# Two-layer adaLN transformer: latent attention with cache, then gated spatial MLP

A Trainium2 kernel in Tile, and a series of changes to it. Each change is traced through the code, then its result is given.

The kernel modulates five 128-token tiles with shift, scale and gate columns from `w_mod`, runs eight attention heads over 768 keys in all (128 for the prompt tile, 640 for each sample tile), then a gated MLP with spatial mixing and a final norm. SBUF holds some small tiles and two large ones, `arR` and `arF`, cut by hand into regions and rings; most operands are split into a high and a low part and multiplied by `mm3`. PSUM is one 4096-column tile, `arP`, from which `dtile` hands out four 1024-column views in rotation. TensorE fills these views, ScalarE and VectorE empty them, and the sync queue moves weights, activations and the DRAM scratch tensors. Tile derives the ordering from each instruction's reads and writes in code order.

## The inputs

The reference program's inputs, by name, type and shape:

~~~text
x_prompt: float32 [1, 128, 1024]
x_sample: float32 [1, 512, 1024]
cache_ckv: float32 [1, 1, 128, 256]
cache_kpe: float32 [1, 1, 128, 64]
c: float32 [1, 1024]
c_ctx: float32 [1024]
norm_g: float32 [2, 1024]
w_mod: float32 [2, 1024, 3072]
b_mod: float32 [2, 3072]
attn_w_in: float32 [1, 1024, 1856]
attn_q_norm_g: float32 [1, 512]
attn_kv_norm_g: float32 [1, 256]
attn_w_uq: float32 [1, 512, 1536]
attn_w_ukv: float32 [1, 256, 2048]
attn_w_o: float32 [1, 1024, 1024]
mlp_w_in: float32 [1, 1024, 6144]
mlp_v_norm_g: float32 [1, 2048]
mlp_v_norm_b: float32 [1, 2048]
mlp_w_s: float32 [1, 8, 128, 128]
mlp_b_s: float32 [1, 8, 128]
mlp_w_o: float32 [1, 2048, 1024]
final_norm_g: float32 [1024]
~~~

## The kernel

This version passes the check below.

~~~python
import numpy as np
import concourse.bass as bass
import concourse.tile as tile
from concourse import mybir
from concourse.masks import make_identity
F32 = mybir.dt.float32
F32R = mybir.dt.float32r
AF = mybir.ActivationFunctionType
ALU = mybir.AluOpType
AX = mybir.AxisListType
P = 128
D = 1024
KD = D // P
NT = 5
TOK = NT * P
NKEY = TOK + P
HEADS = 8
SCALE = 192.0 ** -0.5
EPS = 1e-6
WHOLE = (set(range(8)), set())
TCOLS = 832
R_N = 36864
R_HT = 0
R_W = 10240
R_G = 25600
R_X = 35840
R_V = 0
R_KT = 3072
R_QT = 4608
R_QR = 5888
PT_SLOTS = [7168, 8192, 9216, 22528, 23552, 24576]
R_CQ = 25600
R_CKV = 30720
R_KR = 33792
R_T = 25600
R_VL = 32000
R_WS = [24576, 34560]
F_N = 15616
F_X = 0
F_Y = 5120
F_MOD = 10496
F_RAW = 11520
C_BMOD = 0
C_NG = 48
C_VG = 64
C_VB = 80
C_QG = 96
C_C = 100
C_N = 116
class Ring:
    def __init__(self, lo, hi):
        self.lo, self.hi, self.pos = lo, hi, lo
    def take(self, n):
        if self.pos + n > self.hi:
            self.pos = self.lo
        a = self.pos
        self.pos += n
        return a
def body(tc, nc, i, o):
    from contextlib import ExitStack
    with ExitStack() as ctx:
        sb = ctx.enter_context(tc.tile_pool(name="sb", bufs=1))
        ps = ctx.enter_context(
            tc.tile_pool(name="ps", bufs=1, space=bass.MemoryType.PSUM)
        )
        dr = ctx.enter_context(
            tc.tile_pool(name="dr", bufs=1, space=bass.MemoryType.DRAM)
        )
        _program(tc, nc, i, o, sb, ps, dr)
def _program(tc, nc, i, o, sb, ps, dr):
    arR = sb.tile([P, R_N], F32R, name="arR")[:]
    arF = sb.tile([P, F_N], F32, name="arF")[:]
    ident = sb.tile([P, P], F32, name="ident")[:]
    cst = sb.tile([P, C_N], F32, name="cst")[:]
    silc = sb.tile([P, 16], F32, name="silc")[:]
    s4f = sb.tile([P, 8, 4], F32, name="s4f")[:]
    modc = sb.tile([P, 2, 24, 2], F32, name="modc")[:]
    acol = sb.tile([P, 2, 8, 2], F32, name="acol")[:]
    st = sb.tile([P, 96], F32, name="st")[:]
    cmb = sb.tile([4, 2], F32, name="cmb")[:]
    ones = sb.tile([P, 1], F32, name="ones")[:]
    gco = sb.tile([P, 16], F32, name="gco")[:]
    gro = sb.tile([16, P], F32, name="gro")[:]
    nhalf = sb.tile([P, 1], F32, name="nhalf")[:]
    d_gate = dr.tile([2, 2, 8, P], F32, name="d_gate")
    d_v = dr.tile([NT, P, 2048], F32, name="d_v")
    d_x1 = dr.tile([NT, P, D], F32, name="d_x1")
    d_rs = dr.tile([8, P], F32, name="d_rs")
    def R(a, n):
        return arR[:, a : a + n]
    def F(a, n):
        return arF[:, a : a + n]
    def R3(at, cnt, **kw):
        return arR[:, at : at + cnt].rearrange("p (a b) -> p a b", **kw)
    def F3(at, cnt, **kw):
        return arF[:, at : at + cnt].rearrange("p (a b) -> p a b", **kw)
    arP = ps.tile([P, 4096], F32, name="arP")[:]
    turn = [0]
    def dtile(name):
        a = turn[0] % 4 * 1024
        turn[0] += 1
        return arP[:, a : a + 1024]
    V, S, T, G = nc.vector, nc.scalar, nc.tensor, nc.gpsimd
    def split(h, l, x):
        S.copy(h, x)
        V.tensor_tensor(l, x, h.bitcast(F32), ALU.subtract)
    def mm3(out, a, b, start, stop):
        T.matmul(out, a[0], b[0], start=start, stop=False)
        T.matmul(out, a[0], b[1], start=False, stop=False)
        T.matmul(out, a[1], b[0], start=False, stop=stop)
    def rstd(out, ss, n):
        V.tensor_scalar(out, ss, 1.0 / n, EPS, ALU.mult, ALU.add)
        G.tensor_tensor(out, out, nhalf, ALU.pow)
    scol = [0]
    def col(n=1):
        if scol[0] + n > 96:
            scol[0] = 0
        a = scol[0]
        scol[0] += n
        return st[:, a : a + n]
    cr = F(F_MOD, P)
    nc.sync.dma_start(
        arF[C_C : C_C + 8, F_MOD : F_MOD + P],
        i["c"].rearrange("a (k p) -> (a k) p", p=P),
    )
    nc.sync.dma_start(
        arF[C_C + 8 : C_C + 16, F_MOD : F_MOD + P],
        i["c_ctx"].rearrange("(k p) -> k p", p=P),
    )
    x_src = [i["x_prompt"][0]] + [
        i["x_sample"][0, t * P : (t + 1) * P, :] for t in range(4)
    ]
    for name, at, n in (
        ("b_mod", C_BMOD, 48),
        ("norm_g", C_NG, 16),
        ("mlp_v_norm_g", C_VG, 16),
        ("mlp_v_norm_b", C_VB, 16),
        ("attn_q_norm_g", C_QG, 4),
    ):
        nc.sync.dma_start(
            arF[at : at + n, F_MOD : F_MOD + P],
            i[name].rearrange("a (k p) -> (a k) p", p=P),
        )
    make_identity(nc, ident)
    V.memset(nhalf, -0.5)
    V.memset(ones, 1.0)
    V.tensor_tensor(cmb, ident[0:4, 0:2], ident[0:4, 2:4], ALU.add)
    for t in range(NT):
        nc.sync.dma_start(F(F_X + t * D, D), x_src[t])
    pc = dtile("pc")
    T.transpose(pc[:, :C_N], cr[:C_N], ident[:C_N, :C_N])
    V.tensor_copy(cst, pc[:, :C_N])
    cc = cst[:, C_C : C_C + 16]
    th = col(16)
    S.activation(th, cc, AF.Tanh, scale=0.5)
    V.scalar_tensor_tensor(silc, th, 1.0, cc, ALU.add, ALU.mult)
    V.tensor_scalar(silc, silc, 0.5, None, ALU.mult)
    s4 = R(R_X, 32).rearrange("p (k c) -> p k c", c=4)
    silk = silc.rearrange("p (c k) -> p k c", c=2)
    split(s4[:, :, 0:2], s4[:, :, 2:4], silk)
    V.memset(s4f, 0.0)
    V.tensor_copy(s4f[:, :, 0:2], silk)
    raw = Ring(F_MOD + P, F_N)
    wst = Ring(R_G, R_G + 4 * 2048)
    def wmod(layer, c0, n, k0, nk):
        return i["w_mod"][layer, k0 * P : (k0 + nk) * P, c0 : c0 + n].rearrange(
            "(k p) n -> p k n", p=P
        )
    def mod_half(hf, whole):
        pm = dtile(f"pm{hf}")
        for kk in range(4):
            for part in range(2):
                a = raw.take(1024)
                nc.sync.dma_start(
                    F3(a, 1024, a=2),
                    wmod(0, part * D + hf * 512, 512, 2 * kk, 2),
                )
                out = pm[:4, part * 512 : (part + 1) * 512]
                if 2 * kk + part in whole:
                    for j in range(2):
                        T.matmul(
                            out,
                            s4f[:, 2 * kk + j, :],
                            F(a + j * 512, 512),
                            start=(kk == 0 and j == 0),
                            stop=(kk == 3 and j == 1),
                        )
                    continue
                w = wst.take(2048)
                split(R(w, 1024), R(w + 1024, 1024), F(a, 1024))
                for j in range(2):
                    for hl in range(2):
                        T.matmul(
                            out,
                            s4[:, 2 * kk + j, :],
                            R(w + hl * 1024 + j * 512, 512),
                            start=(kk == 0 and j == 0 and hl == 0),
                            stop=(kk == 3 and j == 1 and hl == 1),
                        )
        return pm
    def mod_cols(hf, pm):
        rows = arF[:4, F_X : F_X + 1024]
        V.tensor_copy(rows[:, :512], pm[:4, :512])
        S.copy(rows[:, 512:], pm[:4, 512:])
        pt = dtile(f"pmt{hf}")
        for b in range(8):
            T.matmul(
                pt[:, 2 * b : 2 * b + 2],
                rows[:, b * P : (b + 1) * P],
                cmb,
                start=True,
                stop=True,
            )
        for part in range(2):
            k0 = part * 8 + hf * 4
            V.tensor_tensor(
                modc[:, 0, k0 : k0 + 4, :],
                pt[:, part * 8 : part * 8 + 8].rearrange("p (k c) -> p k c", c=2),
                cst[:, C_BMOD + k0 : C_BMOD + k0 + 4]
                .unsqueeze(2)
                .to_broadcast([P, 4, 2]),
                ALU.add,
            )
        gain_cols(0, hf * 4, 4)
    def gain_cols(layer, k0, n):
        V.scalar_tensor_tensor(
            acol[:, layer, k0 : k0 + n, :],
            modc[:, layer, 8 + k0 : 8 + k0 + n, :],
            1.0,
            cst[:, C_NG + layer * 8 + k0 : C_NG + layer * 8 + k0 + n]
            .unsqueeze(2)
            .to_broadcast([P, n, 2]),
            ALU.add,
            ALU.mult,
        )
    xnT = F3(F_Y, 5120, a=KD)
    for t in range(NT):
        x = F(F_X + t * D, D)
        ss = col()
        S.activation(F(F_Y + t * D, D), x, AF.Square, accum_out=ss)
        r = col()
        rstd(r, ss, D)
        V.tensor_scalar(x, x, r, None, ALU.mult)
    for t in range(NT):
        x = F(F_X + t * D, D)
        pt = dtile(f"pxt{t}")
        for k in range(KD):
            T.transpose(pt[:, k * P : (k + 1) * P], x[:, k * P : (k + 1) * P], ident)
        V.tensor_copy(
            xnT[:, :, t * P : (t + 1) * P], pt.rearrange("p (k n) -> p k n", n=P)
        )
    def hT(k):
        a = R_HT + k * 1280
        return R(a, 640), R(a + 640, 640)
    def h_half(hf):
        for k in range(4 * hf, 4 * hf + 4):
            h = xnT[:, k, :]
            for c, sl in ((1, slice(0, P)), (0, slice(P, TOK))):
                V.tensor_scalar(
                    h[:, sl],
                    h[:, sl],
                    acol[:, 0, k, c : c + 1],
                    modc[:, 0, k, c : c + 1],
                    ALU.mult,
                    ALU.add,
                )
            H, L = hT(k)
            split(H, L, h)
    ring = Ring(R_W, R_G)
    wtok = []
    def load_tok(k):
        a = raw.take(TCOLS)
        nc.sync.dma_start(F(a, TCOLS), i["attn_w_in"][0, k * P : (k + 1) * P, :TCOLS])
        w = ring.take(2 * TCOLS)
        split(R(w, TCOLS), R(w + TCOLS, TCOLS), F(a, TCOLS))
        wtok.append((R(w, TCOLS), R(w + TCOLS, TCOLS)))
    ptok = {}
    def tok_mm(t, ks):
        if t not in ptok:
            ptok[t] = dtile(f"ptok{t}")
        p = ptok[t]
        for k in ks:
            H, L = hT(k)
            a = [z[:, t * P : (t + 1) * P] for z in (H, L)]
            for pa, pb in ((0, 0), (0, 1), (1, 0)):
                for n0, n1 in ((0, 512), (512, TCOLS)):
                    T.matmul(
                        p[:, n0:n1],
                        a[pa],
                        wtok[k][pb][:, n0:n1],
                        start=(k == 0 and pa == 0 and pb == 0),
                        stop=(k == KD - 1 and pa == 1),
                    )
    cqT = R3(R_CQ, 2560, a=4), R3(R_CQ + 2560, 2560, a=4)
    ckvT = R3(R_CKV, 1536, a=2), R3(R_CKV + 1536, 1536, a=2)
    KR = R(R_KR, NKEY), R(R_KR + NKEY, NKEY)
    COS = F(F_Y + 4352, 512)
    SIN = F(F_Y + 4864, 512)
    RT = [F(F_Y + 2816 + j * 512, 512) for j in range(3)]
    kvg = F(F_Y + 2560, 256)
    def tok_norm(t):
        p = ptok[t]
        tmp = F(F_Y + (t % 2) * 896, 896)
        ss = col(2)
        S.activation(tmp[:, :512], p[:, :512], AF.Square, accum_out=ss[:, 0:1])
        S.activation(tmp[:, 512:768], p[:, 512:768], AF.Square, accum_out=ss[:, 1:2])
        r = col(2)
        V.tensor_scalar(r[:, 0:1], ss[:, 0:1], 1.0 / 512, EPS, ALU.mult, ALU.add)
        V.tensor_scalar(r[:, 1:2], ss[:, 1:2], 1.0 / 256, EPS, ALU.mult, ALU.add)
        G.tensor_tensor(r, r, nhalf.to_broadcast([P, 2]), ALU.pow)
        S.activation(tmp[:, :512], p[:, :512], AF.Identity, scale=r[:, 0:1])
        V.scalar_tensor_tensor(
            tmp[:, 512:768], p[:, 512:768], r[:, 1:2], kvg, ALU.mult, ALU.mult
        )
        V.tensor_copy(
            tmp[:, 768:896].rearrange("p (a b) -> p a b", a=2),
            p[:, 768:832].unsqueeze(1).to_broadcast([P, 2, 64]),
        )
        if t == 0:
            nc.sync.dma_start(o["new_ckv"][0, 0], tmp[:, 512:768])
            nc.sync.dma_start(o["new_kpe"][0, 0], tmp[:, 768:832])
    def tok_turn(t):
        tmp = F(F_Y + (t % 2) * 896, 896)
        pt = dtile(f"ptt{t}")
        for j in range(7):
            T.transpose(pt[:, j * P : (j + 1) * P], tmp[:, j * P : (j + 1) * P], ident)
        c0 = t * P
        k0 = 0 if t == 0 else c0 + P
        split(
            cqT[0][:, :, c0 : c0 + P],
            cqT[1][:, :, c0 : c0 + P],
            pt[:, :512].rearrange("p (k n) -> p k n", n=P),
        )
        split(
            ckvT[0][:, :, k0 : k0 + P],
            ckvT[1][:, :, k0 : k0 + P],
            pt[:, 512:768].rearrange("p (k n) -> p k n", n=P),
        )
        if t == 0:
            split(KR[0][:, :P], KR[1][:, :P], pt[:, 768:896])
        else:
            V.tensor_copy(RT[0][:, (t - 1) * P : t * P], pt[:, 768:896])
    def cache_load():
        tmp = F(F_Y + 1792, 384)
        nc.sync.dma_start(tmp[:, :256], i["cache_ckv"][0, 0])
        nc.sync.dma_start(tmp[:, 256:320], i["cache_kpe"][0, 0])
        V.tensor_copy(tmp[:, 320:384], tmp[:, 256:320])
    def cache_turn():
        tmp = F(F_Y + 1792, 384)
        pt = dtile("pcache")
        for j in range(3):
            T.transpose(pt[:, j * P : (j + 1) * P], tmp[:, j * P : (j + 1) * P], ident)
        split(
            ckvT[0][:, :, P : 2 * P],
            ckvT[1][:, :, P : 2 * P],
            pt[:, :256].rearrange("p (k n) -> p k n", n=P),
        )
        split(KR[0][:, P : 2 * P], KR[1][:, P : 2 * P], pt[:, 256:384])
    SWAP = [(j + 16) % 32 for j in range(32)]
    def rope(x, y, z):
        V.stream_shuffle(y, x, SWAP)
        V.tensor_tensor(z, x, COS, ALU.mult)
        V.tensor_tensor(y, y, SIN, ALU.mult)
        V.tensor_tensor(z, z, y, ALU.add)
    zT = F3(F_X, 5120, a=HEADS)
    def z_tile(f):
        a = raw.take(1024)
        c0 = TCOLS + f * P
        nc.sync.dma_start(
            F3(a, 1024, a=KD),
            i["attn_w_in"][0, :, c0 : c0 + P].rearrange("(k p) n -> p k n", p=P),
        )
        w = ring.take(2048)
        split(R(w, 1024), R(w + 1024, 1024), F(a, 1024))
        pz = dtile(f"pz{f}")
        for k in range(KD):
            H, L = hT(k)
            wk = [R(w + hl * 1024 + k * P, P) for hl in range(2)]
            for n in range(2):
                mm3(
                    pz[:, n * 512 : n * 512 + 320],
                    wk,
                    (H[:, n * 320 : (n + 1) * 320], L[:, n * 320 : (n + 1) * 320]),
                    k == 0,
                    k == KD - 1,
                )
        pz2 = pz.rearrange("p (a b) -> p a b", a=2)[:, :, :320]
        z2 = zT[:, f, :].rearrange("p (a b) -> p a b", a=2)
        S.activation(z2, pz2, AF.Tanh, scale=0.5)
        V.scalar_tensor_tensor(z2, z2, 1.0, pz2, ALU.add, ALU.mult)
    def mod_sum(layer, n, at):
        acc = F3(at, 1024, a=2)
        for kk in range(4):
            a = raw.take(1024)
            nc.sync.dma_start(F3(a, 1024, a=2), wmod(layer, n * 512, 512, 2 * kk, 2))
            for j in range(2):
                k = 2 * kk + j
                w = F(a + j * 512, 512)
                for c in range(2):
                    sc = silc[:, c * 8 + k : c * 8 + k + 1]
                    if k == 0:
                        V.tensor_scalar(acc[:, c, :], w, sc, None, ALU.mult)
                    else:
                        V.scalar_tensor_tensor(
                            acc[:, c, :], w, sc, acc[:, c, :], ALU.mult, ALU.add
                        )
    def mod_fin(layer, n, at):
        acc = F3(at, 1024, a=2)
        pm = dtile(f"pmu{layer}_{n}")
        for j in range(4):
            for c in range(2):
                T.matmul(
                    pm[:, 2 * j + c : 2 * j + c + 1],
                    acc[:, c, j * P : (j + 1) * P],
                    ones,
                    start=True,
                    stop=True,
                )
        b0 = C_BMOD + layer * 24 + n * 4
        V.tensor_tensor(
            modc[:, layer, n * 4 : n * 4 + 4, :],
            pm[:, :8].rearrange("p (k c) -> p k c", c=2),
            cst[:, b0 : b0 + 4].unsqueeze(2).to_broadcast([P, 4, 2]),
            ALU.add,
        )
        if n == 3:
            gain_cols(layer, 0, 8)
        if n == 5:
            V.tensor_copy(
                gco.rearrange("p (c k) -> p c k", c=2),
                modc[:, layer, 16:24, :].rearrange("p k c -> p c k"),
            )
    def gate_rows(layer):
        pg = dtile(f"pg{layer}")
        T.transpose(pg[:16, :P], gco, ident)
        V.tensor_copy(gro, pg[:16, :P])
        nc.sync.dma_start(d_gate[layer].rearrange("c k p -> (c k) p"), gro)
    mod_cols(0, mod_half(0, WHOLE[0]))
    h_half(0)
    for k in range(4):
        load_tok(k)
    pm = mod_half(1, WHOLE[1])
    for t in range(3):
        tok_mm(t, range(4))
    mod_cols(1, pm)
    h_half(1)
    for k in range(4, 8):
        load_tok(k)
    nc.sync.dma_start(kvg, i["attn_kv_norm_g"].partition_broadcast(P)[:, 0, :])
    for t in range(NT):
        tok_mm(t, range(4, 8) if t < 3 else range(8))
        tok_norm(t)
        if t:
            tok_turn(t - 1)
    raw = Ring(F_RAW, F_N)
    nc.sync.dma_start(COS, i["cos_t"])
    nc.sync.dma_start(SIN, i["sin_t"])
    cache_load()
    sums = [(0, 4), (0, 5), (1, 0), (1, 1), (1, 2), (1, 3)]
    accs = [F_MOD, F_Y]
    for f in range(HEADS):
        z_tile(f)
        if f == 0:
            tok_turn(4)
            cache_turn()
            rope(RT[0], RT[1], RT[2])
            split(KR[0][:, 2 * P :], KR[1][:, 2 * P :], RT[2])
        if f in (1, 4):
            mod_sum(*sums[f // 3], accs[f // 3])
        if f in (4, 7):
            mod_fin(*sums[f // 3 - 1], accs[f // 3 - 1])
    ring.hi = PT_SLOTS[3]
    ring.pos = R_W
    KT = R(R_KT, NKEY), R(R_KT + NKEY, NKEY)
    QT = R(R_QT, TOK), R(R_QT + TOK, TOK)
    QR = [R(R_QR + j * TOK, TOK) for j in range(2)]
    VT = [
        (R(R_V + kt * 512, 256), R(R_V + kt * 512 + 256, 256)) for kt in range(6)
    ]
    PT = [(R(a, 512), R(a + 512, 512)) for a in PT_SLOTS]
    PR = [F(F_Y + q * TOK, TOK) for q in range(4)] + [F(F_Y + 2560, P)]
    wuq = {}
    wukv = {}
    def load_pair(pr):
        w = ring.take(3072)
        for kk in range(2):
            a = raw.take(768)
            nc.sync.dma_start(
                F3(a, 768, a=2),
                i["attn_w_uq"][
                    0, 2 * kk * P : (2 * kk + 2) * P, pr * 384 : (pr + 1) * 384
                ].rearrange("(k p) n -> p k n", p=P),
            )
            for j in range(2):
                k = 2 * kk + j
                x = F(a + j * 384, 384)
                x = x.rearrange("p (e n) -> p e n", e=2)
                g = cst[:, C_QG + k : C_QG + k + 1]
                for c0, at, n in ((0, 0, P), (P, 256, 64)):
                    H = R3(w + k * 384 + at, 2 * n, a=2)
                    L = R3(w + 1536 + k * 384 + at, 2 * n, a=2)
                    xx = x[:, :, c0 : c0 + n]
                    S.activation(H, xx, AF.Identity, scale=g)
                    V.scalar_tensor_tensor(
                        L, xx, g, H.bitcast(F32), ALU.mult, ALU.subtract
                    )
        wuq[pr] = [
            (R(w + k * 384, 384), R(w + 1536 + k * 384, 384)) for k in range(4)
        ]
        w = ring.take(2048)
        a = raw.take(1024)
        nc.sync.dma_start(
            F3(a, 1024, a=2),
            i["attn_w_ukv"][0, :, pr * 512 : (pr + 1) * 512].rearrange(
                "(k p) n -> p k n", p=P
            ),
        )
        split(R(w, 1024), R(w + 1024, 1024), F(a, 1024))
        wukv[pr] = [(R(w + k * 512, 512), R(w + 1024 + k * 512, 512)) for k in range(2)]
    def q_proj(h):
        pr, e = divmod(h, 2)
        p = dtile(f"pq{h}")
        for k in range(4):
            a = [z[:, e * P : (e + 1) * P] for z in wuq[pr][k]]
            for n in range(2):
                sl = slice(n * 320, (n + 1) * 320)
                mm3(
                    p[:, n * 512 : n * 512 + 320],
                    a,
                    (cqT[0][:, k, sl], cqT[1][:, k, sl]),
                    k == 0,
                    k == 3,
                )
        split(
            QT[0].rearrange("p (a b) -> p a b", a=2),
            QT[1].rearrange("p (a b) -> p a b", a=2),
            p.rearrange("p (a b) -> p a b", a=2)[:, :, :320],
        )
    def k_proj(h):
        pr, e = divmod(h, 2)
        p = dtile(f"pk{h}")
        for k in range(2):
            a = [z[:, e * 256 : e * 256 + P] for z in wukv[pr][k]]
            for n in range(2):
                sl = slice(n * 384, (n + 1) * 384)
                mm3(
                    p[:, n * 512 : n * 512 + 384],
                    a,
                    (ckvT[0][:, k, sl], ckvT[1][:, k, sl]),
                    k == 0,
                    k == 1,
                )
        split(
            KT[0].rearrange("p (a b) -> p a b", a=2),
            KT[1].rearrange("p (a b) -> p a b", a=2),
            p.rearrange("p (a b) -> p a b", a=2)[:, :, :384],
        )
    def qr_proj(pr):
        p = dtile(f"pqr{pr}")
        for k in range(4):
            a = [z[:, 256:384] for z in wuq[pr][k]]
            for c0, n0, n in ((0, 0, 384), (384, 512, 256)):
                mm3(
                    p[:, n0 : n0 + n],
                    a,
                    (cqT[0][:, k, c0 : c0 + n], cqT[1][:, k, c0 : c0 + n]),
                    k == 0,
                    k == 3,
                )
        x0 = RT[0].rearrange("p (a b) -> p a b", a=2)
        S.copy(x0[:, 0, :], p[:, P:384])
        S.copy(x0[:, 1, :], p[:, 512:768])
        rope(RT[0], RT[1], RT[2])
        for e in range(2):
            hi = slice(64 * e, 64 * e + 64)
            lo = slice(64 - 64 * e, 128 - 64 * e)
            for src, sl in ((p[:, :P], slice(0, P)), (RT[2], slice(P, TOK))):
                H = QR[e][hi, sl]
                S.copy(H, src[hi])
                V.tensor_tensor(
                    QR[e][lo, sl], src[hi], H.bitcast(F32), ALU.subtract
                )
    def v_proj(pr):
        for k0, nk in ((0, 4), (4, 2)):
            p = dtile(f"pv{pr}_{k0}")
            for kt in range(k0, k0 + nk):
                out = p[:, (kt - k0) * 256 : (kt - k0 + 1) * 256]
                for k in range(2):
                    b = [
                        z.rearrange("p (e n) -> p e n", e=2)[:, :, P:]
                        for z in wukv[pr][k]
                    ]
                    a = [z[:, k, kt * P : (kt + 1) * P] for z in ckvT]
                    mm3(out, a, b, k == 0, k == 1)
            dst = R3(R_V + k0 * 512, nk * 512, a=nk)
            split(
                dst[:, :, :256],
                dst[:, :, 256:],
                p[:, : nk * 256].rearrange("p (a b) -> p a b", a=nk),
            )
    def score_tile(h, q):
        e = h % 2
        p = dtile(f"psc{h}_{q}")
        qs = slice(q * P, (q + 1) * P)
        spans = [(0, 0, 256)] if q == 0 else [(P, 0, 320), (P + 320, 512, 320)]
        for a, b, s0, s1 in (
            (QT[0], KT[0], True, False),
            (QT[0], KT[1], False, False),
            (QT[1], KT[0], False, False),
            (QR[e], KR[0], False, False),
            (QR[e], KR[1], False, True),
        ):
            for c0, n0, n in spans:
                T.matmul(
                    p[:, n0 : n0 + n], a[:, qs], b[:, c0 : c0 + n], start=s0, stop=s1
                )
        if q == 0:
            sc = p[:, :P]
            pr = PR[4]
            pv = pr
        else:
            sc = p.rearrange("p (a b) -> p a b", a=2)[:, :, :320]
            pr = PR[q - 1]
            pv = pr.rearrange("p (a b) -> p a b", a=2)
        c = col(3)
        V.tensor_reduce(
            c[:, 0:1], sc, AX.X if q == 0 else AX.XY, ALU.max
        )
        V.tensor_scalar(c[:, 0:1], c[:, 0:1], -SCALE, None, ALU.mult)
        S.activation(
            pv, sc, AF.Exp, bias=c[:, 0:1], scale=SCALE, accum_out=c[:, 1:2]
        )
        V.reciprocal(c[:, 2:3], c[:, 1:2])
        S.activation(pr, pr, AF.Identity, scale=c[:, 2:3])
    def pt_head(h):
        for k0, nk in ((0, 2), (2, 2), (4, 1)):
            p = dtile(f"ppt{h}_{k0}")
            for kt in range(k0, k0 + nk):
                for q in range(4):
                    at = (kt - k0) * 512 + q * P
                    T.transpose(
                        p[:, at : at + P], PR[q][:, kt * P : (kt + 1) * P], ident
                    )
            if nk == 1:
                T.transpose(p[:, 512:640], PR[4], ident)
                split(PT[5][0][:, :P], PT[5][1][:, :P], p[:, 512:640])
            for kt in range(k0, k0 + nk):
                split(PT[kt][0], PT[kt][1], p[:, (kt - k0) * 512 : (kt - k0) * 512 + 512])
    def o_head(h):
        e = h % 2
        vs = slice(e * P, (e + 1) * P)
        po = dtile(f"po{h}")
        for kt in range(5):
            mm3(
                po[:, :512],
                [z[:, vs] for z in VT[kt + 1]],
                PT[kt],
                kt == 0,
                kt == 4,
            )
        mm3(
            po[:, 512:640],
            [z[:, vs] for z in VT[0]],
            [z[:, :P] for z in PT[5]],
            True,
            True,
        )
        for sl, src in ((slice(P, TOK), po[:, :512]), (slice(0, P), po[:, 512:640])):
            V.scalar_tensor_tensor(
                zT[:, h, sl], src, 0.5, zT[:, h, sl], ALU.mult, ALU.mult
            )
    load_pair(0)
    q_proj(0)
    k_proj(0)
    qr_proj(0)
    v_proj(0)
    load_pair(1)
    gT = [(R(R_G + h * 1280, TOK), R(R_G + h * 1280 + 640, TOK)) for h in range(HEADS)]
    WO = [20480, 10240, 12288, 14336, 16384, 18432, 22528, None]
    wo = []
    for h in range(HEADS):
        for q in (1, 2, 3, 4, 0):
            score_tile(h, q)
        if h < HEADS - 1:
            q_proj(h + 1)
        pt_head(h)
        if h < HEADS - 1:
            k_proj(h + 1)
            if h % 2 == 1:
                qr_proj((h + 1) // 2)
        o_head(h)
        if h % 2 == 1 and h < HEADS - 1:
            v_proj((h + 1) // 2)
            if h < HEADS - 3:
                load_pair((h + 3) // 2)
        if h == 0:
            gate_rows(0)
        if h in (0, 2, 4, 6):
            mod_sum(*sums[2 + h // 2], F_MOD)
        if h in (1, 3, 5, 7):
            mod_fin(*sums[2 + h // 2], F_MOD)
    for h in range(HEADS):
        split(gT[h][0], gT[h][1], zT[:, h, :])
    for k in range(HEADS):
        a = raw.take(1024)
        nc.sync.dma_start(F(a, 1024), i["attn_w_o"][0, k * P : (k + 1) * P, :])
        if k < 7:
            H, L = R(WO[k], 1024), R(WO[k] + 1024, 1024)
        else:
            H, L = R(24576, 1024), R(R_X, 1024)
        split(H, L, F(a, 1024))
        wo.append((H, L))
    gbc = F3(F_X, 2048, a=2)
    def load_gate(layer, dst):
        nc.sync.dma_start(
            dst,
            d_gate[layer].rearrange("c k p -> c (k p)").partition_broadcast(P),
        )
    load_gate(0, gbc)
    pwo = {}
    def o_mm(t):
        p = pwo[t] = dtile(f"pwo{t}")
        ts_ = slice(t * P, (t + 1) * P)
        for k in range(HEADS):
            a = [z[:, ts_] for z in gT[k]]
            for n in range(2):
                ns = slice(n * 512, (n + 1) * 512)
                mm3(p[:, ns], a, [z[:, ns] for z in wo[k]], k == 0, k == HEADS - 1)
    def o_norm(t):
        c = 1 if t == 0 else 0
        x = F(F_Y + (t % 3) * D, D)
        nc.sync.dma_start(x, x_src[t])
        p = pwo[t]
        xn = F(F_Y + 3 * D, D)
        V.tensor_tensor(xn, p, gbc[:, c, :], ALU.mult)
        V.tensor_tensor(x, x, xn, ALU.add)
        nc.sync.dma_start(d_x1[t], x)
        ss = col()
        S.activation(xn, x, AF.Square, accum_out=ss)
        r = col()
        rstd(r, ss, D)
        S.activation(xn, x, AF.Identity, scale=r)
    def h_turn(t):
        c = 1 if t == 0 else 0
        ts_ = slice(t * P, (t + 1) * P)
        xn = F(F_Y + 3 * D, D)
        hh = F(F_Y + 4 * D, D)
        pt = dtile(f"ph{t}")
        for k in range(KD):
            T.transpose(pt[:, k * P : (k + 1) * P], xn[:, k * P : (k + 1) * P], ident)
        h3 = hh.rearrange("p (k n) -> p k n", n=P)
        V.tensor_tensor(
            h3,
            pt.rearrange("p (k n) -> p k n", n=P),
            acol[:, 1, :, c : c + 1].to_broadcast([P, KD, P]),
            ALU.mult,
        )
        V.tensor_tensor(
            h3, h3, modc[:, 1, 0:8, c : c + 1].to_broadcast([P, KD, P]), ALU.add
        )
        hr = R3(R_HT, 10240, a=KD)
        split(hr[:, :, ts_], hr[:, :, 640 + t * P : 640 + (t + 1) * P], h3)
    for t in range(NT):
        o_mm(t)
        if t:
            h_turn(t - 1)
        o_norm(t)
    ring = Ring(R_W, R_W + 7 * 2048)
    bst = F(F_MOD, NT * 24).rearrange("p (t c n) -> p t c n", t=NT, c=4)
    wsr = F3(F_Y, 1024, a=8)
    def ws_load():
        nc.sync.dma_start(wsr, i["mlp_w_s"][0].rearrange("g p q -> p g q"))
        V.tensor_reduce(F(F_MOD + 120, 8), wsr, AX.X, ALU.add)
    def ws_turn():
        prs = dtile("prs")
        T.transpose(prs[:8, :P], F(F_MOD + 120, 8), ident)
        rsr = arF[:8, F_MOD + 128 : F_MOD + 128 + P]
        V.tensor_copy(rsr, prs[:8, :P])
        nc.sync.dma_start(d_rs[:], rsr)
        pws = dtile("pws")
        for g in range(8):
            T.transpose(pws[:, g * P : (g + 1) * P], wsr[:, g, :], ident)
        for hf in range(2):
            dst = R(R_WS[hf], 1024).rearrange("p (g s n) -> p g s n", g=4, s=2)
            split(
                dst[:, :, 0, :],
                dst[:, :, 1, :],
                pws[:, hf * 512 : (hf + 1) * 512].rearrange("p (g n) -> p g n", n=P),
            )
    def v_load(c):
        wv = []
        for kk in range(4):
            a = raw.take(1024)
            nc.sync.dma_start(
                F3(a, 1024, a=2),
                i["mlp_w_in"][
                    0, 2 * kk * P : (2 * kk + 2) * P, 2048 + c * 512 : 2048 + (c + 1) * 512
                ].rearrange("(k p) n -> p k n", p=P),
            )
            w = ring.take(2048)
            split(R(w, 1024), R(w + 1024, 1024), F(a, 1024))
            for j in range(2):
                wv.append((R(w + j * 512, 512), R(w + 1024 + j * 512, 512)))
        return wv
    def v_tile(c, t, wv):
        p = dtile(f"pv1_{c}_{t}")[:, :512]
        ts_ = slice(t * P, (t + 1) * P)
        for k in range(KD):
            mm3(p, [z[:, ts_] for z in hT(k)], wv[k], k == 0, k == KD - 1)
        vt = F(F_X + 2048 + ((c * NT + t) % 6) * 512, 512)
        S.activation(vt, p, AF.Gelu_apprx_tanh)
        nc.sync.dma_start(d_v[t, :, c * 512 : (c + 1) * 512], vt)
        V.bn_stats(bst[:, t, c, :], vt)
    for c in range(4):
        wv = v_load(c)
        for t in range(NT):
            v_tile(c, t, wv)
            if c == 0 and t == 1:
                h_turn(4)
            if t == 2:
                if c == 0:
                    ws_load()
                    mod_sum(1, 4, F_Y + D)
                elif c == 1:
                    ws_turn()
                    mod_sum(1, 5, F_Y + 2 * D)
                elif c == 2:
                    mod_fin(1, 4, F_Y + D)
                    mod_fin(1, 5, F_Y + 2 * D)
                else:
                    gate_rows(1)
    mv = sb.tile([P, NT, 2], F32, name="mv")[:]
    for t in range(NT):
        V.bn_aggr(mv[:, t, :], bst[:, t].rearrange("p c n -> p (c n)"))
    V.tensor_scalar(mv[:, :, 1], mv[:, :, 1], EPS, None, ALU.add)
    G.tensor_tensor(mv[:, :, 1], mv[:, :, 1], nhalf.to_broadcast([P, NT]), ALU.pow)
    fy = Ring(F_Y, F_Y + 8 * 640)
    ebuf = F_MOD + 256
    tT = {}
    rb = {}
    def load_uz(c0):
        a = raw.take(1024)
        nc.sync.dma_start(
            F3(a, 1024, a=KD),
            i["mlp_w_in"][0, :, c0 : c0 + P].rearrange("(k p) n -> p k n", p=P),
        )
        w = ring.take(2048)
        split(R(w, 1024), R(w + 1024, 1024), F(a, 1024))
        return w
    def uz_mm(name, w):
        p = dtile(name)
        for k in range(KD):
            H, L = hT(k)
            wk = [R(w + hl * 1024 + k * P, P) for hl in range(2)]
            for n in range(2):
                ns = slice(n * 320, (n + 1) * 320)
                mm3(
                    p[:, n * 512 : n * 512 + 320],
                    wk,
                    (H[:, ns], L[:, ns]),
                    k == 0,
                    k == KD - 1,
                )
        return p.rearrange("p (a b) -> p a b", a=2)[:, :, :320]
    def f_tile(f):
        g = f // 2
        fs = slice(f * P, (f + 1) * P)
        if f % 2 == 0:
            rb[g] = F(ebuf + (g % 2) * 256, 256)
            nc.sync.dma_start(rb[g][:, :P], d_rs[g].partition_broadcast(P))
            nc.sync.dma_start(rb[g][:, P:], i["mlp_b_s"][0, g].partition_broadcast(P))
        vl = F3(fy.take(640), 640, a=NT)
        nc.sync.dma_start(vl, d_v[:, :, fs].rearrange("t p n -> p t n"))
        wu = load_uz(f * P)
        wz = load_uz(4096 + f * P)
        for t in range(NT):
            V.tensor_scalar(
                vl[:, t, :],
                vl[:, t, :],
                mv[:, t, 0:1],
                mv[:, t, 1:2],
                ALU.subtract,
                ALU.mult,
            )
        va = R_VL + (f % 2) * 1280
        vh = R3(va, 640, a=NT), R3(va + 640, 640, a=NT)
        split(vh[0], vh[1], vl)
        ws = R(R_WS[g // 4] + (g % 4) * 256, 256)
        sa = fy.take(640)
        s = F3(sa, 640, a=NT)
        u = F3(fy.take(640), 640, a=2)
        zz = F3(fy.take(640), 640, a=2)
        s2 = F3(sa, 640, a=2)
        def mix_s():
            pa, pb = dtile(f"psa{f}"), dtile(f"psb{f}")
            for t in range(NT):
                out = pa[:, t * 256 : (t + 1) * 256] if t < 4 else pb[:, :256]
                T.matmul(out, vh[0][:, t, :], ws, start=True, stop=False)
                T.matmul(out, vh[1][:, t, :], ws, start=False, stop=True)
            gcol = cst[:, C_VG + f : C_VG + f + 1]
            e = F(ebuf + 512 + (f % 2) * P, P)
            V.scalar_tensor_tensor(
                e,
                rb[g][:, :P],
                cst[:, C_VB + f : C_VB + f + 1],
                rb[g][:, P:],
                ALU.mult,
                ALU.add,
            )
            pa4 = pa.rearrange("p (t s n) -> p t s n", t=4, s=2)
            S.activation(s[:, :4, :], pa4[:, :, 1, :], AF.Identity, scale=gcol)
            S.activation(s[:, 4, :], pb[:, P:256], AF.Identity, scale=gcol)
            V.tensor_tensor(s, s, e.unsqueeze(1).to_broadcast([P, NT, P]), ALU.add)
            V.scalar_tensor_tensor(
                s[:, :4, :], pa4[:, :, 0, :], gcol, s[:, :4, :], ALU.mult, ALU.add
            )
            V.scalar_tensor_tensor(
                s[:, 4, :], pb[:, :P], gcol, s[:, 4, :], ALU.mult, ALU.add
            )
        if f > 0:
            mix_s()
        pu = uz_mm(f"pu{f}", wu)
        S.activation(u, pu, AF.Gelu_apprx_tanh)
        if f > 0:
            V.tensor_tensor(s2, s2, u, ALU.mult)
        pz = uz_mm(f"pzz{f}", wz)
        S.activation(zz, pz, AF.Tanh, scale=0.5)
        V.scalar_tensor_tensor(zz, zz, 1.0, pz, ALU.add, ALU.mult)
        if f == 0:
            mix_s()
            V.tensor_tensor(s2, s2, u, ALU.mult)
        V.scalar_tensor_tensor(s2, s2, 0.5, zz, ALU.mult, ALU.mult)
        ta = R_T + (f % 5) * 1280
        tT[f] = R(ta, 640), R(ta + 640, 640)
        split(tT[f][0], tT[f][1], F(sa, 640))
    mix = F3(F_X, 5120, a=NT)
    def out_quarter(j, last):
        ww = []
        for k in range(4):
            a = raw.take(1024)
            r0 = (4 * j + k) * P
            nc.sync.dma_start(F(a, 1024), i["mlp_w_o"][0, r0 : r0 + P, :])
            w = ring.take(2048)
            split(R(w, 1024), R(w + 1024, 1024), F(a, 1024))
            ww.append((R(w, 1024), R(w + 1024, 1024)))
        if last:
            gb = F3(F_RAW, 2048, a=2)
            load_gate(1, gb)
            fg = F(F_Y + 2 * D, D)
            nc.sync.dma_start(fg, i["final_norm_g"].partition_broadcast(P))
            for t in range(NT):
                x = F(F_RAW + (2 + t % 2) * D, D)
                nc.sync.dma_start(x, d_x1[t])
                m = mix[:, t, :]
                V.tensor_tensor(m, m, gb[:, int(t == 0), :], ALU.mult)
                V.tensor_tensor(m, m, x, ALU.add)
        for t in range(NT):
            p = dtile(f"pmo{j}_{t}")
            ts_ = slice(t * P, (t + 1) * P)
            m = mix[:, t, :]
            halves = [slice(n * 512, (n + 1) * 512) for n in range(2)]
            def mms(k, ns):
                mm3(
                    p[:, ns],
                    [z[:, ts_] for z in tT[4 * j + k]],
                    [z[:, ns] for z in ww[k]],
                    k == 0,
                    k == 3,
                )
            if not last:
                for k in range(4):
                    for ns in halves:
                        mms(k, ns)
                if j == 0:
                    S.copy(m, p)
                else:
                    V.tensor_tensor(m, p, m, ALU.add)
                continue
            ss = col(2)
            tmp = F(F_Y + (t % 2) * D, D)
            for n, ns in enumerate(halves):
                for k in range(4):
                    mms(k, ns)
                V.tensor_tensor(tmp[:, ns], p[:, ns], gb[:, int(t == 0), ns], ALU.mult)
                V.tensor_tensor(m[:, ns], m[:, ns], tmp[:, ns], ALU.add)
                S.activation(
                    tmp[:, ns], m[:, ns], AF.Square, accum_out=ss[:, n : n + 1]
                )
            r = col()
            V.tensor_tensor(r, ss[:, 0:1], ss[:, 1:2], ALU.add)
            rstd(r, r, D)
            dst = (
                o["y_prompt"][0]
                if t == 0
                else o["y_sample"][0, (t - 1) * P : t * P, :]
            )
            for ns in halves:
                V.scalar_tensor_tensor(m[:, ns], m[:, ns], r, fg[:, ns], ALU.mult, ALU.mult)
                nc.sync.dma_start(dst[:, ns], m[:, ns])
    for f in range(16):
        f_tile(f)
        if f % 4 == 0 and f > 0:
            out_quarter(f // 4 - 1, False)
    out_quarter(3, True)
_INS = [
    "x_prompt", "x_sample", "cache_ckv", "cache_kpe", "c", "c_ctx", "norm_g",
    "w_mod", "b_mod", "attn_w_in", "attn_q_norm_g", "attn_kv_norm_g", "attn_w_uq",
    "attn_w_ukv", "attn_w_o", "mlp_w_in", "mlp_v_norm_g", "mlp_v_norm_b", "mlp_w_s",
    "mlp_b_s", "mlp_w_o", "final_norm_g",
]
_OUTS = [
    ("y_prompt", (1, 128, 1024)),
    ("y_sample", (1, 512, 1024)),
    ("new_ckv", (1, 1, 128, 256)),
    ("new_kpe", (1, 1, 128, 64)),
]
def _rope_tables():
    f32 = np.float32
    tok = np.arange(512)
    row, colm = (tok // 64).astype(f32), (tok % 64).astype(f32)
    inv = f32(1.0) / (
        f32(10000.0) ** (np.arange(0, 32, 2, dtype=f32) / f32(32.0))
    ).astype(f32)
    cos = np.empty((64, 512), f32)
    sin = np.empty((64, 512), f32)
    for r in range(64):
        ang = (row if r < 32 else colm) * inv[r % 16]
        cos[r] = np.cos(ang)
        sin[r] = np.sin(ang) * (-1.0 if r % 32 < 16 else 1.0)
    return (
        np.ascontiguousarray(np.concatenate([cos, cos])),
        np.ascontiguousarray(np.concatenate([sin, sin])),
    )
def kernel(**inputs):
    import concourse.bacc as _bacc
    from concourse.bass_utils import run_bass_kernel_spmd as _run
    nc = _bacc.Bacc("TRN2", target_bir_lowering=False, num_devices=1)
    arrays = {n: np.ascontiguousarray(inputs[n]) for n in _INS}
    arrays["cos_t"], arrays["sin_t"] = _rope_tables()
    ins = {
        n: nc.dram_tensor(
            f"in_{n}", a.shape, mybir.dt.from_np(a.dtype), kind="ExternalInput"
        ).ap()
        for n, a in arrays.items()
    }
    outs = {
        n: nc.dram_tensor(f"out_{n}", s, F32, kind="ExternalOutput").ap()
        for n, s in _OUTS
    }
    with tile.TileContext(nc) as tc:
        body(tc, nc, ins, outs)
    r = _run(nc, [{f"in_{n}": a for n, a in arrays.items()}], core_ids=[0])
    return tuple(r.results[0][f"out_{n}"] for n, _ in _OUTS)
~~~

## The check

Each version is built for the chip and then run in the instruction-level simulator with its race detector on. The run must end, and the outputs must be finite and agree with the reference within bounds. A version can fail by a data race (a PSUM bank conflict among them), a semaphore race, a deadlock, NaN or inf, wrong values, a read of memory that it has not written, or a refusal by the build. The simulator fills memory that was never written with NaN and refuses most reads of bytes that still belong to an earlier tile. Tile gives a tile its slot at its first write; tiles of one tag take their slots in the order in which the code first writes them, while other ready work may be reordered; a deadlock over slots is found when the kernel is built.

## Change 1, to the kernel above

~~~diff
--- before.py
+++ after.py
@@ -465,10 +465,12 @@
             cache_turn()
             rope(RT[0], RT[1], RT[2])
             split(KR[0][:, 2 * P :], KR[1][:, 2 * P :], RT[2])
-        if f in (1, 4):
-            mod_sum(*sums[f // 3], accs[f // 3])
-        if f in (4, 7):
-            mod_fin(*sums[f // 3 - 1], accs[f // 3 - 1])
+        if f < 6:
+            mod_sum(*sums[f], accs[f % 2])
+        if f >= 2:
+            mod_fin(*sums[f - 2], accs[f % 2])
+        if f == 4:
+            gate_rows(0)
     ring.hi = PT_SLOTS[3]
     ring.pos = R_W
     KT = R(R_KT, NKEY), R(R_KT + NKEY, NKEY)
~~~

The z_tile loop now calls mod_sum for all six entries of sums, alternating between the two accs buffers, calls mod_fin two iterations later, and also calls gate_rows(0) at f == 4. Two things are to be checked: whether each accs buffer still holds the sum for sums[f - 2] when mod_fin reads it, and whether gco holds the finished layer-0 gates whenever gate_rows(0) reads it.

In iteration f, `mod_sum(*sums[f], accs[f % 2])` stands above `mod_fin(*sums[f - 2], accs[f % 2])`, and f and f - 2 have the same parity, so both calls name one buffer. The k == 0 step of `mod_sum` is `V.tensor_scalar(acc[:, c, :], w, sc, None, ALU.mult)`, a plain overwrite. accs[0] receives (0, 4) at f = 0. At f = 2 it is overwritten with (1, 0), and only then do the matmuls of `mod_fin` read it for (0, 4). At f = 3, accs[1] likewise holds (1, 1) when (0, 5) is finished.

For layer 0, `gco` is copied from `modc[:, layer, 16:24, :]` under `if n == 5:`, at f = 3. `gate_rows(0)` at f == 4 and again at h == 0 follows that copy, so the order holds, but the contents are layer 1's sums plus layer 0's bias. The attention loop's `sums[2 + h // 2]` reaches indices 2 to 5 and repairs only layer 1's entries. `d_gate[0]` carries the wrong gates into `gbc`, `o_norm` multiplies by them, and both y outputs are wrong.

Verdict: it gives wrong values.

Result: the version gave wrong values.

~~~text
output 0 (1, 128, 1024): relative error 1.327e+00 (under 2e-2 is asked for); farthest at (0, 74, 697): -45.349979400634766 for 53.066009521484375
output 1 (1, 512, 1024): relative error 1.375e+00 (under 2e-2 is asked for); farthest at (0, 499, 217): 83.08948516845703 for -42.861087799072266
output 2 (1, 1, 128, 256): relative error 4.991e-07 (under 2e-2 is asked for); farthest at (0, 0, 38, 17): -7.578662872314453 for -7.578671932220459
output 3 (1, 1, 128, 64): relative error 5.237e-07 (under 2e-2 is asked for); farthest at (0, 0, 39, 27): -7.7789788246154785 for -7.778985977172852
~~~

## Change 2, to the kernel above

~~~diff
--- before.py
+++ after.py
@@ -61,7 +61,7 @@
     with ExitStack() as ctx:
         sb = ctx.enter_context(tc.tile_pool(name="sb", bufs=1))
         ps = ctx.enter_context(
-            tc.tile_pool(name="ps", bufs=1, space=bass.MemoryType.PSUM)
+            tc.tile_pool(name="ps", bufs=4, space=bass.MemoryType.PSUM)
         )
         dr = ctx.enter_context(
             tc.tile_pool(name="dr", bufs=1, space=bass.MemoryType.DRAM)
@@ -94,12 +94,8 @@
         return arR[:, at : at + cnt].rearrange("p (a b) -> p a b", **kw)
     def F3(at, cnt, **kw):
         return arF[:, at : at + cnt].rearrange("p (a b) -> p a b", **kw)
-    arP = ps.tile([P, 4096], F32, name="arP")[:]
-    turn = [0]
     def dtile(name):
-        a = turn[0] % 4 * 1024
-        turn[0] += 1
-        return arP[:, a : a + 1024]
+        return ps.tile([P, 1024], F32, tag="d", name=name)[:]
     V, S, T, G = nc.vector, nc.scalar, nc.tensor, nc.gpsimd
     def split(h, l, x):
         S.copy(h, x)
~~~

The single arP tile and its turn counter are replaced by one [P, 1024] PSUM tile per dtile call, under tag "d" with four buffers. Two things are to be checked: whether every "d" tile's last access can complete before the fourth later tile's first write, including pm and ptok held across calls, and whether the four slots fit PSUM with each matmul output inside one bank.

Around the longest-held tiles, first writes under the tag come in the order pm1, ptok0, ptok1, ptok2, pmt1, ptt0, ptt1, ptok3. The fourth after pm1 is pmt1, whose matmuls read `rows`, which the two copies out of pm1 have filled. The fourth after ptok0 is ptt0, and `tok_norm(0)` precedes `tok_turn(0)`. For ptok1 it is ptt1, written at t = 2 after `tok_norm(1)` at t = 1. For ptok2 it is ptok3, written at t = 3 after `tok_norm(2)`. Every other tile sees at most one later first write before its last read, such as psb for psa. Four slots therefore always suffice.

A [P, 1024] F32 tile takes 4096 bytes, and four take 16,384. The Trainium skill, page "PSUM — Partial Sum Buffer", gives each partition 16 KiB in eight 2 KiB banks, so each slot is two whole banks. Wide outputs start at column 0 or 512 and span at most 512 columns; packed ones are 1, 2, 128 or 256 wide at multiples of their width. Each output stays inside one bank.

Verdict: it passes the check.

Result: the version passed the check.

## Change 3, to the kernel above

~~~diff
--- before.py
+++ after.py
@@ -631,7 +631,7 @@
             pv, sc, AF.Exp, bias=c[:, 0:1], scale=SCALE, accum_out=c[:, 1:2]
         )
         V.reciprocal(c[:, 2:3], c[:, 1:2])
-        S.activation(pr, pr, AF.Identity, scale=c[:, 2:3])
+        V.tensor_scalar(pr, pr, c[:, 2:3], None, ALU.mult)
     def pt_head(h):
         for k0, nk in ((0, 2), (2, 2), (4, 1)):
             p = dtile(f"ppt{h}_{k0}")
~~~

The softmax normalisation in score_tile, an in-place scaling of pr by c[:, 2:3], moves from a ScalarE activation to a VectorE tensor_scalar. Two things are to be checked: whether the reciprocal in c[:, 2:3] and the Exp output in pr have both landed before tensor_scalar reads them, and whether the transposes in pt_head read PR only after the scaled values are written.

In `score_tile`, the Exp activation on ScalarE writes `pv`, a view of all of `pr`, and the sum in `c[:, 1:2]`. `V.reciprocal(c[:, 2:3], c[:, 1:2])` reads that sum, and `tensor_scalar` then reads `pr` and `c[:, 2:3]`. The Trainium skill, page "VectorE: DVE Perf Modes", says the pipeline drain does not make a same-engine read-after-write safe and that a semaphore does. Tile records both read-after-write pairs, one across engines and one within VectorE, and generates the waits. Input and output are the same elements, so each value is replaced at its own address, and the product matches Identity with `scale=c[:, 2:3]`.

`score_tile` runs for q = 1, 2, 3, 4, 0 and scales PR[0] to PR[3], 640 columns each, and PR[4], 128 columns. `pt_head(h)` comes after all five calls, and its TensorE transposes read those same columns of `arF`. Each transpose thus depends on the `tensor_scalar` that last wrote its source and waits for VectorE. The next head's Exp overwrites PR behind those transposes, so the scaled values stay in place until read.

Verdict: it passes the check.

Result: the version passed the check.
